# A change to a kernel

A Trainium2 kernel in raw Bass. Each change is traced through the code before it is run; then its result is given, and at the end why.

## The inputs

From the reference program:

~~~python
D_MODEL = 1024
BATCH = 1
SEQ = 256
DEPTH = 2
N_MIXERS = 2
N_MAMBA = (DEPTH + 1) // 2
N_MOBA = DEPTH // 2
SSM_EXPAND = 2
SSM_D_INNER = SSM_EXPAND * D_MODEL
SSM_HEAD_DIM = 64
SSM_HEADS = SSM_D_INNER // SSM_HEAD_DIM
SSM_GROUPS = 8
SSM_HEADS_PER_GROUP = SSM_HEADS // SSM_GROUPS
SSM_STATE = 128
SSM_CONV = 4
SSM_CHUNK = 256
SSM_CONV_DIM = SSM_D_INNER + 2 * SSM_GROUPS * SSM_STATE
SSM_IN_DIM = SSM_D_INNER + SSM_CONV_DIM + SSM_HEADS
ATTN_HEAD_DIM = 64
ATTN_HEADS = D_MODEL // ATTN_HEAD_DIM
MOBA_BLOCK = 256
MOBA_TOPK = 3
MOBA_Q_CHUNK = 16
ALIBI_MAX_BIAS = 8.0
D_FF = 2816
RMS_EPS = 1e-6
N_A_LAYERS = (DEPTH + 1) // 2
N_B_LAYERS = DEPTH // 2
Q_BLOCK = 128
SB_HEADS = 16
SB_HEAD_DIM = D_MODEL // SB_HEADS
DSA_HEADS = 16
DSA_LATENT = 128
DSA_V_DIM = D_MODEL // DSA_HEADS
IDX_HEADS = 8
IDX_DIM = 64
TOPK_MAX = 256
DSA_IN = DSA_HEADS * DSA_LATENT + DSA_LATENT + IDX_HEADS * IDX_DIM + IDX_DIM + IDX_HEADS
NUM_BUCKETS = 32
MAX_DISTANCE = 128
CONV_W = 3
def setup_inputs(seed=0):
    out = dict(first_inputs(seed))
    for name, value in second_inputs(seed + 1).items():
        if name != "x":
            out[name + "_2"] = value
    return out
def setup_inputs(seed=0):
    import zlib
    import numpy as np
    out = dict(_drawn_inputs(seed))
    spreads = {}
    factors = {'ssm_conv_b': 6.287,
     'ssm_d': 5.198,
     'ssm_norm_w': 3.286,
     'ada_b_2': 3.425,
     'norm_mix_2': 3.035,
     'norm_ffn_2': 2.69,
     'dsa_q_norm_2': 8.0,
     'dsa_k_norm_2': 8.0,
     'ffn_conv_b_2': 8.0}
    for name, (base, spread) in spreads.items():
        noise = np.random.default_rng([zlib.crc32(name.encode()), seed]).standard_normal(out[name].shape)
        drawn = base * np.exp(spread * noise) if base else spread * noise
        out[name] = __import__('jax').numpy.asarray(drawn.astype(out[name].dtype))
    for name, factor in factors.items():
        out[name] = (out[name] * factor).astype(out[name].dtype)
    return out
~~~

## The kernel

This version passes the check below. Parts that the changes do not touch are left out, as marked.

~~~python
from contextlib import ExitStack
import numpy as np
import concourse.bass as bass
from concourse import mybir
F32 = mybir.dt.float32
F32R = mybir.dt.float32r
BF16 = mybir.dt.bfloat16
ALU = mybir.AluOpType
ACT = mybir.ActivationFunctionType
AX = mybir.AxisListType
P = 128
T = 256
D = 1024
KT = D // P
DFF = 2816
HD = 64
NFB = DFF // 256
# ... lines 18 to 21 left out
SIDE_WEIGHT = {"item": 18, "fold": 17, "gate": 13, "gate_fold": 12}
AHEAD = 2
NRAW = 6
NW = 3
# ... lines 26 to 30 left out
STAGES = ["ffn", "mamba", "ffn", "ffn", "moba", "ffn", "sb", "cffn", "dsa", "cffn"]
NJOB = len(STAGES)
RESCALED = 6
GROUP_HEADS = 4
GROUPS = {"ffn": NFB, "cffn": NFB, "mamba": 8, "moba": 4, "sb": 4, "dsa": 4}
NBLK = {"ffn": 3 * NFB, "cffn": 3 * NFB, "mamba": 32, "moba": 16, "sb": 16, "dsa": 15}
# ... lines 37 to 95 left out
def side_table():
    table = {}
    for st in MODS_OF:
        work = side_list(st)
        total, at = sum(SIDE_WEIGHT[w[0]] for w in work), 0
# ... lines 101 to 107 left out
class Plan:
    def __init__(self, stages):
        self.stages = stages
        self.first = [sum(NBLK[k] for k in stages[:st]) for st in range(len(stages))]
        self.nblk = sum(NBLK[k] for k in stages)
        self.base, self.tally = {}, {}
        total = {}
        for st, kind in enumerate(stages):
            for name, n in self.steps(st, kind).items():
                self.base.setdefault(name, {})[st] = total.get(name, 0)
                total[name] = total.get(name, 0) + n
            for name in total:
                self.base[name].setdefault(st, total[name])
        for name in total:
            for st in range(len(stages)):
                self.base[name].setdefault(st, 0)
            self.base[name][len(stages)] = total[name]
        self.total = total
    def steps(self, st, kind):
# ... lines 127 to 132 stand in the diff
            out |= {"silu": g, "mul": g, "ahi": g, "alo": g}
        if kind == "cffn":
            out |= {"cid": 2 * g, "tap1": 2 * g, "tap2": 2 * g}
        if kind == "mamba":
            out |= {"dtr": 1, "dtc": 1, "dtp": 1, "dta": 12, "dtx": 4, "acp": 1, "acv": 3, "sq0": 1, "cid": 2 * g, "tap": 6 * g,
                    "sil": 3 * g, "acg": g, "xt": g, "cb": g, "br": 4 * g, "xdt": g, "cbs": g, "dx": g,
                    "dec": 4 * g, "wv": 4 * g, "yc": g, "y1": g, "zw": g, "yz": g, "ysq": g, "yn": g, "yac": g,
                    "ahi": g, "alo": g, "rs2p": 1, "rs2": 2, "xr": 8}
        if kind in ("moba", "sb", "dsa"):
            out |= {"sc": 4 * g, "qev": g, "lg": 4 * g, "ptp": 4 * g, "ptc": 4 * g, "pv": 2 * g,
                    "ahi": 2 * g, "alo": 2 * g}
        if kind in ("moba", "sb"):
# ... lines 145 to 154 left out
class Steps:
    def __init__(self, eng, plan, sems):
        self.eng, self.plan, self.sems = eng, plan, sems
# ... lines 158 to 163 left out
    def inc(self, name, ins):
        ins.then_inc(self.sems[name], 1)
        self.plan.tally[name] = self.plan.tally.get(name, 0) + self.trips
        return ins
    def wait(self, name, st, i=0, a=0, b=0):
        v = self.plan.base[name][st] + b + 1
        v = i * a + v if a else v
        if isinstance(v, int) and v <= 0:
            return
        self.eng.wait_ge(self.sems[name], v)
    def block(self, st, i=0, a=0, b=0):
        return self.plan.first[st] + b + i * a
def build(nc, weights, mods, params, consts, xin, out, stages=None):
    stages = stages or STAGES
    plan = Plan(stages)
    NST = len(stages)
    with ExitStack() as ctx:
        def sb(name, shape, dt=F32):
            return ctx.enter_context(nc.sbuf_tensor(name, shape, dt))
        raw = [sb(f"raw{s}", [P, 2048]) for s in range(NRAW)]
        w_hi = [sb(f"w_hi{s}", [P, 2048], F32R) for s in range(NW)]
        w_lo = [sb(f"w_lo{s}", [P, 2048], F32R) for s in range(NW)]
# ... lines 186 to 192 left out
        work3 = work[:, :].rearrange("p (k t) -> p k t", k=KT)
        modws = sb("modws", [P, 6144])
        modw = [modws[:, 1536 * s:1536 * (s + 1)] for s in range(4)]
        macc = sb("macc", [P, 3072])
        modv = sb("modv", [P, NJOB, 24])
# ... lines 198 to 203 left out
        cact = sb("cact", [P, NJOB * 8])
        rstd = sb("rstd", [P, T])
        sel = sb("sel", [64, 512], F32R)
        acg = sb("acg", [64, 384], F32R)[:, :]
        a_hi = sb("a_hi", [P, 2, T], F32R)
        a_lo = sb("a_lo", [P, 2, T], F32R)
        z_hi, z_lo = h_hi[:, 0:2, :], h_lo[:, 0:2, :]
        mix = sb("mix", [P, 6144])
        first_mod = [mix[:, 2048 * n:2048 * n + 2048] for n in range(3)] + [modws[:, 0:2048]]
        gatew = mix[:, 2048:6144].rearrange("p (a n) -> p a n", a=4)
        turned = [mix[:, 2048:3584], mix[:, 3584:5120]]
        gacc, gtr = work[:, 0:1024], work[:, 1024:2048]
        gfold = sb("gfold", [P, 32])[:, :]
        bank = [ctx.enter_context(nc.psum_tensor(f"bank{n}", [P, 512], F32)) for n in range(8)]
        scratch = nc.dram_tensor("scratch", (16, 384), F32, kind="Internal").ap()
# ... lines 219 to 225 stand in the diff
        s_modw = [sem(f"modw{s}") for s in range(4)]
        s_in, s_c, s_head, s_par, s_ones, s_con = (sem(n) for n in ("in", "c", "head", "par", "ones", "con"))
        s_out, s_rel, s_bias, s_raw_half = (sem(n) for n in ("out", "relst", "bias", "raw_half"))
        s_late_mod = [sem(f"late_mod{n}") for n in range(4)]
        def view(off, *dims):
            n = int(np.prod(dims))
            v = mix[:, off:off + n]
            if len(dims) == 2:
                v = v.rearrange("p (a b) -> p a b", a=dims[0])
            if len(dims) == 3:
                v = v.rearrange("p (a b c) -> p a b c", a=dims[0], b=dims[1])
# ... lines 237 to 240 left out
        def con_(name, rows=P):
            o, w = CONSTS[name]
            return con[0:rows, o:o + w]
        ident_b, below_b, above_b = conb[:, 0:P], conb[:, P:2 * P], conb[:, 2 * P:3 * P]
        eps_c, eps128_c, one_c = small[:, 0:1], small[:, 1:2], small[:, 2:3]
        def acc(m):
            return bank[m // 2][:, (m % 2) * T:(m % 2 + 1) * T]
        sq2 = view(0, KT, T)
        rstd2 = mix[:, 2048:2304]
# ... lines 250 to 258 left out
        sqa = view(3840, 2, T)
# ... lines 260 to 266 left out
        Q = view(0, 4, T)
        KB = view(1024, 2, T)
# ... lines 269 to 271 left out
        S = work[:, 0:1536].rearrange("p (h c) -> p h c", h=4)
# ... lines 273 to 280 left out
        bias = view(3584, 4, T)
# ... lines 282 to 287 left out
        block = ctx.enter_context(nc.Block())
        @block.sync
        def _(eng):
            k = Steps(eng, plan, sems)
            for n in range(KT - 2):
                if n >= 4:
                    eng.wait_ge(sems["mo"], n - 3)
                eng.dma_start(first_mod[n % 4], mods[n][:, 0:2048]).then_inc(s_mo[n % 4], 16)
# ... lines 296 to 299 left out
            for n, (chunk, c) in enumerate(LATE_MODS):
                eng.wait_ge(sems["mo"], chunk - 3)
                eng.dma_start(first_mod[chunk % 4][:, c], mods[chunk][:, c]).then_inc(s_late_mod[n], 16)
            def load(g):
                if g < plan.nblk:
                    if g >= NRAW:
                        eng.wait_ge(sems["wlo"], g - NRAW + 1)
                    if g == 0:
                        eng.dma_start(raw[0][:, 0:1024], weights[0][:, 0:1024]).then_inc(s_raw_half, 16)
                        eng.dma_start(raw[0][:, 1024:2048], weights[0][:, 1024:2048]).then_inc(s_raw[0], 16)
                        return
                    eng.dma_start(raw[g % NRAW][:, :], weights[g]).then_inc(s_raw[g % NRAW], 16)
            def load_mod(q):
                if q < 16 * (NST - 1):
                    if q < 4:
                        eng.wait_ge(sems["mo"], 11)
                    else:
                        eng.wait_ge(sems["macc"], q - 3)
                    half = q % 2
                    eng.dma_start(modw[q % 4], mods[KT + q // 2][:, half * 1536:(half + 1) * 1536]).then_inc(s_modw[q % 4], 16)
# ... lines 320 to 333 left out
            for m in range(KT):
                eng.wait_ge(sems["xup"], plan.base["xup"][NST - 1] + m + 1)
# ... lines 336 to 338 left out
        def _(eng):
            k = Steps(eng, plan, sems)
# ... lines 341 to 344 left out
            def first_split():
                eng.wait_ge(s_raw_half, 16)
                eng.activation(w_hi[0][:, 0:1024], raw[0][:, 0:1024], ACT.Copy).then_inc(sems["half"], 1)
                eng.wait_ge(s_raw[0], 16)
                eng.activation(w_hi[0][:, 1024:2048], raw[0][:, 1024:2048], ACT.Copy).then_inc(sems["whi"], 1)
            def mixer_constants():
# ... lines 351 to 357 left out
                eng.activation(ws_hi[:, :], par_("wsmall"), ACT.Copy).then_inc(sems["const"], 1)
            def gate_weights(rnd):
                if rnd:
                    eng.wait_ge(sems["go"], 4)
                else:
                    eng.wait_ge(sems["mo"], 9)
                for n in range(4):
                    eng.dma_start(gatew[:, n, :], mods[4 * rnd + n][:, 2048:3072]).then_inc(s_gate, 16)
            def split(st, i=0, a=0, b=0):
                g = k.block(st, i, a, b + AHEAD)
                if g >= plan.nblk:
                    return
                eng.wait_ge(s_raw[g % NRAW], 16 * (g // NRAW) + 16)
                if g >= NW:
                    eng.wait_ge(sems["blk"], g - NW + 1)
                eng.activation(w_hi[g % NW][:, :], raw[g % NRAW][:, :], ACT.Copy).then_inc(sems["whi"], 1)
            def rs(out_, in_, scale, eps, name, st, i=0, a=0, b=0):
                k.inc(name[0], eng.activation(out_, in_, ACT.Ln, bias=eps, scale=scale))
                k.wait(name[0], st, i, a, b)
                return k.inc(name[1], eng.activation(out_, out_, ACT.Exp, scale=-0.5))
            def norm(st):
                eng.preload_act_table_set(EXP_LN)
                final = st == RESCALED
                for m in range(KT):
                    if st:
                        k.wait("xup", st - 1, b=m)
                    elif m == 0:
                        eng.wait_ge(s_in, 16)
                    k.inc("sq", eng.activation(work3[:, m, :], x[:, m, :], ACT.Square))
                    if final:
                        k.inc("sq", eng.activation(sq2[:, m, :], x[:, m, :], ACT.Square, scale=par_("gfin", m, 1)))
# ... lines 389 to 396 stand in the diff
                    k.wait("t", st, b=m)
                    k.inc("hhi", eng.activation(h_hi[:, m, :], work3[:, m, :], ACT.Identity,
                                                bias=modv[:, st, m:m + 1]))
                if st == 0:
                    split(0, b=1 - AHEAD)
                    gate_weights(0)
            def ffn(st):
                def gate(i, a, b):
                    split(st, i, a, b)
                    eng.wait_ge(sems["blk"], k.block(st, i, a, b) + 1)
                    k.wait("mul", st, i, 1, -1)
                    k.inc("silu", eng.activation(sg, bank[4][:, :].rearrange("p (a t) -> p a t", a=2), ACT.Silu))
                def up(i, a, b):
                    split(st, i, a, b)
                def down(i, a, b):
                    split(st, i, a, b)
                    hi(i, a, b)
                def hi(i, a, b):
                    final = i == NFB - 1
                    if (a or b) and not final:
                        eng.wait_ge(sems["blk"], k.block(st, i, a, b) + 1)
# ... lines 418 to 431 left out
            def cffn(st):
# ... lines 433 to 435 left out
                def taps(i, up):
                    b, dst = bank[5 if up else 4], cu if up else cg
                    k.wait("mul", st, i, 1, -1)
                    for m in range(2):
                        t = 22 * up + m
                        ins = eng.activation(dst[:, m, :], b[:, m * T:(m + 1) * T], ACT.Identity,
                                             scale=cw(i, t, 2), bias=cw(i, t, 3))
                    k.inc("cid", ins)
                def gate(i, a, b):
                    split(st, i, a, b)
                    eng.wait_ge(sems["blk"], k.block(st, i, a, b) + 1)
                    taps(i, 0)
                def up(i, a, b):
# ... lines 449 to 451 left out
                    eng.wait_ge(sems["blk"], k.block(st, i, a, b) + 1)
                    taps(i, 1)
                def hi(i, a, b):
                    final = i == NFB - 1
                    if (a or b) and not final:
                        eng.wait_ge(sems["blk"], k.block(st, i, a, b) + 1)
# ... lines 458 to 470 left out
            def done(st, i, a, b):
                eng.wait_ge(sems["blk"], k.block(st, i, a, b) + 1)
            def mamba(st):
# ... lines 474 to 500 left out
                def body(i, a, b):
                    more = i > 0
# ... lines 503 to 544 left out
            def heads(st, kind):
                n = GROUPS[kind]
                scale = 0.125 if kind == "moba" else 1.0
                def softmax(i, h):
# ... lines 549 to 559 left out
                    for c0, c1, tt in ((0, 128, 0), (128, 384, 1)):
                        ins = eng.activation(S[:, h, c0:c1], S[:, h, c0:c1], ACT.Exp, scale=scale,
                                             bias=nmx[:, 2 * h + tt:2 * h + tt + 1],
                                             accum_out=sums[:, 2 * h + tt:2 * h + tt + 1])
                    k.inc("ex", ins)
                def normalise(i, h):
# ... lines 566 to 568 left out
                    for c0, c1, tt in ((0, 128, 0), (128, 384, 1)):
                        ins = eng.activation(S[:, h, c0:c1], S[:, h, c0:c1], ACT.Copy,
                                             scale=rcp[:, 2 * h + tt:2 * h + tt + 1])
# ... lines 572 to 592 left out
                def evac(name, dst, b, sc=1.0):
                    return k.inc(name, eng.activation(dst, b[:, :].rearrange("p (a t) -> p a t", a=2), ACT.Copy,
                                                      scale=sc))
                def load_bias(i):
                    if i > 0:
                        k.wait("lg", st, i, 4, -1)
                    eng.dma_start(bias, biases[:, 4 * i:4 * i + 4, :]).then_inc(s_bias, 16)
# ... lines 600 to 674 left out
            def sparse_front(st):
                two = dict(a=2)
# ... lines 677 to 703 left out
            programs = {"ffn": ffn, "cffn": cffn, "mamba": mamba, "moba": lambda st: heads(st, "moba"),
                        "sb": lambda st: heads(st, "sb"), "dsa": lambda st: heads(st, "dsa")}
            for st, kind in enumerate(stages):
# ... lines 707 to 710 left out
        @block.vector
        def _(eng):
            k = Steps(eng, plan, sems)
            eng.memset(eps_c, EPS)
            eng.memset(eps128_c, EPS * P)
            eng.memset(one_c, 1.0)
            def mixer_constants():
                eng.wait_ge(s_con, 16)
                eng.tensor_scalar(below_b, con_("tri"), 1.0, -NEG, ALU.subtract, ALU.mult).then_inc(sems["late"], 1)
                eng.wait_ge(sems["const"], 1)
                eng.tensor_tensor(ws_lo[:, :], par_("wsmall"), ws_hi[:, :], ALU.subtract).then_inc(sems["late"], 1)
            def split(st, i=0, a=0, b=0):
                g = k.block(st, i, a, b + AHEAD)
                if g >= plan.nblk:
                    return
# ... lines 726 to 731 stand in the diff
                    ins = eng.tensor_tensor(w_lo[0][:, c], raw[0][:, c], w_hi[0][:, c], ALU.subtract)
                ins.then_inc(sems["wlo"], 1)
            def fold(j, n):
                if n == 0:
                    eng.wait_ge(sems["macc"], 16 * j)
                half, w = n % 2, 1536
                flat = turned[half]
                c, f = slice(w * half, w * half + w), slice(w // 32 * half, w // 32 * (half + 1))
                if n < 2:
                    k.inc("fold", eng.transpose(flat, macc[:, c]))
                else:
                    k.wait("fold", j, b=n - 2)
                    k.inc("fold", eng.tensor_reduce(folded[j % 3][:, f],
                                                    flat.rearrange("p (b c) -> p b c", c=32), AX.X, ALU.add))
            def gather(st, n, step):
                for kind, what in SIDE.get((st, n, step), ()):
                    if kind == "item":
                        item(what)
                    elif kind == "fold":
                        fold(*what)
                    elif kind == "gate":
                        first_gate(what)
                    else:
                        first_gate_fold(what)
            def item(q):
                m, c = macc[:, 1536 * (q % 2):1536 * (q % 2 + 1)], cact[:, KT + q // 2:KT + q // 2 + 1]
                eng.wait_ge(s_modw[q % 4], 16 * (q // 4) + 16)
                if q % 16 < 2:
                    if q < 2:
                        k.wait("mods", 0)
                    else:
                        k.wait("fold", q // 16, b=q % 2)
                    ins = eng.tensor_scalar(m, modw[q % 4], c, None, ALU.mult)
                else:
                    eng.wait_ge(sems["macc"], q - 1)
                    ins = eng.scalar_tensor_tensor(out=m, in0=modw[q % 4], scalar=c, in1=m,
                                                   op0=ALU.mult, op1=ALU.add)
                ins.then_inc(sems["macc"], 1)
            def first_gate(n):
# ... lines 771 to 773 left out
                else:
                    eng.wait_ge(sems["go"], n)
                    ins = eng.scalar_tensor_tensor(out=gacc, in0=gatew[:, n % 4, :], scalar=cact[:, n:n + 1],
                                                   in1=gacc, op0=ALU.mult, op1=ALU.add)
                ins.then_inc(sems["go"], 1)
            def first_gate_fold(n):
                eng.wait_ge(sems["go"], KT + n)
                if n == 0:
                    eng.transpose(gtr, gacc).then_inc(sems["go"], 1)
                else:
                    eng.tensor_reduce(gfold, gtr.rearrange("p (b c) -> p b c", c=32), AX.X,
                                      ALU.add).then_inc(sems["go"], 1)
            def tiles(st, c0, c1, at):
                sums = bank[7][:, at:at + 4 * (c1 - c0)].rearrange("p (c j) -> p c j", j=4)
                for j in range(4):
                    r = slice(32 * j, 32 * j + 32)
                    ins = eng.tensor_tensor(modv[r, st, c0:c1], sums[r, :, j],
                                            par_("modb", 24 * st + c0, c1 - c0)[r, :], ALU.add)
                return ins
            def modulation(st):
                k.wait("mods", st)
                mv = modv[:, st, :]
                if st:
                    ins = tiles(st, 0, 24, 0)
                else:
                    eng.wait_ge(s_head, 16)
                    ins = eng.tensor_tensor(mv[:, 0:16], bank[7][:, 0:16], par_("modb", 0, 16), ALU.add)
                ins.then_inc(sems["xst"], 1)
                eng.wait_ge(sems["xst"], 2 * st + 1)
                if st and stages[st] == "ffn":
                    eng.tensor_scalar(mv[:, 16:24], mv[:, 16:24], 0.5, None, ALU.mult)
                eng.tensor_scalar(gs[:, st, :], mv[:, 8:16], 1.0, None, ALU.add).then_inc(sems["xst"], 1)
                eng.wait_ge(sems["xst"], 2 * st + 2)
# ... lines 807 to 816 stand in the diff
                    k.wait("rstd", st, b=1)
                    k.wait("ms2", st, b=2)
                    r = rstd2
                    k.inc("ms2", eng.tensor_tensor(r, r, rstd[:, :], ALU.mult))
                    k.wait("ms2", st, b=3)
                k.wait("modv", st)
                for m in range(KT):
                    k.inc("t", eng.scalar_tensor_tensor(out=work3[:, m, :], in0=x[:, m, :],
                                                        scalar=gs[:, st, m:m + 1], in1=r,
                                                        op0=ALU.mult, op1=ALU.mult))
                for m in range(KT):
                    k.wait("hhi", st, b=m)
# ... lines 829 to 834 stand in the diff
                            out=x[:, m, :], in0=x[:, m, :], scalar=par_("gfin", m, 1), in1=rstd[:, :],
                            op0=ALU.mult, op1=ALU.mult))
                if st == 0:
                    split(0, b=-1)
            def residual(st):
                if st == 0:
                    eng.wait_ge(sems["gmods"], 1)
                    tiles(0, 16, 24, 96).then_inc(sems["go"], 1)
                    eng.wait_ge(sems["go"], KT + 3)
                    eng.tensor_scalar(modv[:, 0, 16:24], modv[:, 0, 16:24], 0.5, None,
                                      ALU.mult).then_inc(sems["go"], 1)
                    eng.wait_ge(sems["go"], KT + 4)
# ... lines 847 to 860 stand in the diff
                    for m in two:
                        if token:
                            k.wait("xr", st, b=m)
# ... lines 864 to 869 stand in the diff
                def up(i, a, b):
                    split(st, i, a, b)
                    eng.wait_ge(sems["blk"], k.block(st, i, a, b) + 1)
                    k.wait("silu", st, i, 1, 0)
                    k.wait("alo", st, i, 1, -1)
                    k.inc("mul", eng.tensor_tensor(act, sg, bank[5][:, :].rearrange("p (a t) -> p a t", a=2),
                                                   ALU.mult))
                def lo(i):
                    final = i == NFB - 1
                    k.wait("ahi", st, i, 1, 0)
                    k.inc("alo", eng.tensor_tensor(z_lo if final else a_lo[:, :, :], act,
                                                   z_hi if final else a_hi[:, :, :], ALU.subtract))
                def down(i, a, b):
                    split(st, i, a, b)
                    lo(i)
                gate(0, 0, 0)
                up(0, 0, 1)
                lo(0)
# ... lines 888 to 896 left out
            def cffn(st):
# ... lines 898 to 915 left out
                def up(i, a, b):
# ... lines 917 to 919 left out
                    k.wait("alo", st, i, 1, -1)
                    k.wait("tap2", st, i, 2, 1)
                    k.inc("mul", eng.tensor_tensor(act, sg, cu, ALU.mult))
                def lo(i):
                    final = i == NFB - 1
                    k.wait("ahi", st, i, 1, 0)
                    k.inc("alo", eng.tensor_tensor(z_lo if final else a_lo[:, :, :], act,
                                                   z_hi if final else a_hi[:, :, :], ALU.subtract))
# ... lines 928 to 940 left out
            def mamba(st):
                two = dict(a=2)
# ... lines 943 to 973 left out
                def cum():
# ... lines 975 to 980 left out
                    lo = slice(32, 64)
# ... lines 982 to 1008 left out
                def gate_z(i):
                    k.wait("sil", st, i, 3, -1)
                    k.wait("alo", st, i, 1, -2)
# ... lines 1012 to 1020 left out
                def lo(i):
                    k.wait("ahi", st, i, 1, -1)
                    k.inc("alo", eng.tensor_tensor(a_lo[:, :, :], yn, a_hi[:, :, :], ALU.subtract))
# ... lines 1024 to 1027 left out
                def body(i, a, b):
                    more = i > 0
# ... lines 1030 to 1076 left out
            def heads(st, kind):
                n = GROUPS[kind]
                scale = 0.125 if kind == "moba" else 1.0
# ... lines 1080 to 1122 left out
                def out_lo(i, p):
                    k.wait("ahi", st, i, 2, p - 2)
                    b = bank[5 if kind == "dsa" else 4]
                    k.inc("alo", eng.tensor_tensor(a_lo[:, p, :], b[:, p * T:(p + 1) * T], a_hi[:, p, :],
                                                   ALU.subtract))
# ... lines 1128 to 1209 left out
            eng.wait_ge(sems["cact"], 1)
            for n in range(KT - 2):
# ... lines 1212 to 1214 left out
                else:
                    eng.wait_ge(sems["mo"], n)
                    ins = eng.scalar_tensor_tensor(out=macc[:, 0:2048], in0=first_mod[n % 4], scalar=cact[:, n:n + 1],
                                                   in1=macc[:, 0:2048], op0=ALU.mult, op1=ALU.add)
                ins.then_inc(sems["mo"], 1)
            for n, (chunk, cols) in enumerate(LATE_MODS):
                eng.wait_ge(s_late_mod[n], 16)
                eng.wait_ge(sems["mo"], KT - 2 + n)
                for c in (slice(512, 1024), slice(0, 512)) if n == 3 else (cols,):
                    eng.scalar_tensor_tensor(out=macc[:, c], in0=first_mod[chunk % 4][:, c],
                                             scalar=cact[:, chunk:chunk + 1], in1=macc[:, c],
                                             op0=ALU.mult, op1=ALU.add).then_inc(sems["mo"], 1)
            first_split()
            modulation(0)
            for st, kind in enumerate(stages):
                norm(st)
                programs[kind](st)
                if st + 1 < NST:
                    modulation(st + 1)
                residual(st)
        @block.tensor
# ... lines 1236 to 1242 stand in the diff
                eng.matmul(dst, ah, bh, start=start, stop=False, skip_group_check=skip)
                eng.matmul(dst, ah, bl, start=False, stop=False, skip_group_check=skip)
                return eng.matmul(dst, al, bh, start=False, stop=stop, skip_group_check=skip)
            def gemm(dst, st, i=0, a=0, b=0, tokens=False, first=False, between=None):
                hi, lo = [w.rearrange("p (k n) -> p k n", k=KT) for w in begin(st, i, a, b)]
                both = [(m, slice(m * P, (m + 1) * P), dst[:, m * T:(m + 1) * T]) for m in range(2)]
                if first:
                    for kk in range(KT):
                        k.wait("hhi", st, b=kk)
                        for m, part, d in both:
                            eng.matmul(d, hi[:, kk, part], h_hi[:, kk, :], start=kk == m == 0, stop=False,
                                       skip_group_check=True)
                            eng.matmul(d, lo[:, kk, part], h_hi[:, kk, :], start=False, stop=False,
                                       skip_group_check=True)
                    for kk in range(KT):
                        k.wait("hlo", st, b=kk)
                        for m, part, d in both:
                            mm = eng.matmul(d, hi[:, kk, part], h_lo[:, kk, :], start=False, stop=kk == KT - 1,
                                            skip_group_check=True)
                else:
                    for m, part, d in both:
# ... lines 1264 to 1269 stand in the diff
                            else:
                                mm = three(d, hi[:, kk, part], lo[:, kk, part], h_hi[:, kk, :], h_lo[:, kk, :],
                                           kk == 0, kk == KT - 1)
                mm.then_inc(sems["blk"], 1)
            def gemm_out(st, i=0, a=0, b=0, ready=None, fresh=False):
                hi, lo = [w.rearrange("p (k n) -> p k n", k=2) for w in begin(st, i, a, b)]
                for kk in range(2):
                    ready(kk)
                    for m in range(KT):
                        part = slice(m * P, (m + 1) * P)
                        mm = three(acc(m), hi[:, kk, part], lo[:, kk, part], a_hi[:, kk, :], a_lo[:, kk, :],
                                   fresh and kk == m % 2 == 0, False, True)
                mm.then_inc(sems["blk"], 1)
            def first_modulation():
                for n in [*range(8, 16), *range(4, 8), *range(4)]:
                    eng.wait_ge(sems["mo"], 8 if n >= 8 else 10 if n >= 4 else 11)
                    mm = eng.matmul(bank[7][:, n:n + 1], macc[:, n * P:(n + 1) * P], con_("ones")[:, 0:1],
                                    start=True, stop=True)
                k.inc("mods", mm)
            def modulation(st):
                k.wait("fold", st, b=3)
                k.wait("modv", st - 1)
                k.inc("mods", eng.matmul(bank[7][:, 0:96], con_("fold"), folded[st % 3][:, 0:96], start=True, stop=True))
            def squares(st, pair):
                final = st == RESCALED
                for m in (2 * pair, 2 * pair + 1):
                    for r in range(2 if final else 1):
                        k.wait("sq", st, b=(2 * m + r) if final else m)
                        mm = eng.matmul(bank[6][:, r * T:(r + 1) * T], con_("ones"), (sq2 if r else work3)[:, m, :],
# ... lines 1299 to 1304 stand in the diff
                        squares(0, pair)
                    first_modulation()
            def ffn(st):
                kind = stages[st]
                free4, per4, free5, per5 = ("silu", 1, "mul", 1) if kind == "ffn" else ("tap2", 2, "tap2", 2)
                def gate(i, a, b, first=False):
                    if not first:
                        k.wait(free4, st, i, per4, -per4)
                    gemm(bank[4], st, i, a, b, first=first)
                def up(i, a, b, first=False):
                    if not first:
                        k.wait(free5, st, i, per5, -1)
                    gemm(bank[5], st, i, a, b)
                def down(i, a, b, fresh=False):
                    gemm_out(st, i, a, b, lambda kk: k.wait("alo", st, i, 1, -1) if kk == 0 else None, fresh)
# ... lines 1320 to 1332 left out
                last(st, lambda: k.wait("alo", st, b=n))
            def last(st, ready):
                hi, lo = [w.rearrange("p (k n) -> p k n", k=2) for w in begin(st, 0, 0, NBLK[stages[st]] - 1)]
                ready()
                ffn = stages[st] in ("ffn", "cffn")
                ahi, alo = (z_hi, z_lo) if ffn else (a_hi, a_lo)
                more = st + 1 < NST
                if st == 0:
                    eng.wait_ge(sems["const"], 1)
                    eng.wait_ge(sems["late"], 2)
                    eng.wait_ge(sems["go"], KT + 2)
                    eng.matmul(bank[7][:, 96:128], con_("fold"), gfold, start=True,
# ... lines 1345 to 1363 stand in the diff
            def mamba(st):
                def timestep():
                    k.wait("rstd", st)
                    for kk in range(KT):
                        ws = slice(40 * kk, 40 * kk + 32)
                        mm = three(bank[6][0:32, 0:T], ws_hi[:, ws], ws_lo[:, ws], h_hi[:, kk, :], h_lo[:, kk, :],
                                   kk == 0, kk == KT - 1)
                    k.inc("dtr", mm)
                def timestep_columns():
                    k.wait("dtc", st)
                    for tt in range(2):
                        mm = eng.transpose(bank[6][:, T + 32 * tt:T + 32 * tt + 32], dtrow[:, tt * P:(tt + 1) * P],
                                           con_("ident")[0:32, 0:32])
                    k.inc("dtp", mm)
                tri, ones = con_("tri"), con_("ones")
                def cum():
# ... lines 1380 to 1382 left out
                    eng.matmul(bank[6][:, T + 32:T + 64], ones, d0, start=True, stop=False)
# ... lines 1384 to 1388 left out
                def rows(i, off, h, free):
                    free()
                    b = bank[6 + h % 2]
                    eng.matmul(b[:, 0:384], sel[:, h * P:(h + 1) * P], acg, start=True, stop=False,
                               skip_group_check=True)
# ... lines 1394 to 1396 left out
                def parts(i):
                    k.wait("sil", st, i, 3, 0)
                    for m in range(2):
                        for tt in range(2):
                            mm = eng.transpose(bank[4][:, tt * T + m * P:tt * T + (m + 1) * P],
# ... lines 1402 to 1415 left out
                def y_out(i):
                    k.wait("dec", st, i, 4, -2)
                    k.wait("xdt", st, i, 1, -1)
                    for h in range(4):
# ... lines 1420 to 1423 left out
                        mm = eng.matmul(bank[6][rows_, c0 + P:c0 + T], xdt[:, 1, ch], S[:, h, T:384],
                                        start=False, stop=True)
                    k.inc("yc", mm)
                def body(i, a, b):
                    more = i > 0
# ... lines 1429 to 1443 left out
                    if more:
                        gemm_out(st, i, a, b + 3, lambda kk: k.wait("alo", st, i, 1, -1) if kk == 0 else None, i == 1)
# ... lines 1446 to 1456 left out
                last(st, lambda: k.wait("alo", st, b=n - 1))
            def heads(st, kind):
                n = GROUPS[kind]
                def scores(i):
# ... lines 1461 to 1468 left out
                    else:
                        k.wait(*free[7][:1], st, i, *free[7][1:])
                        for h in range(4):
                            if h % 2 == 0:
                                k.wait("qsq", st, i, 2, h // 2)
                            for tt in range(2):
                                q2 = qsq[h // 2][:, (h % 2) * T + tt * P:(h % 2) * T + (tt + 1) * P]
                                mm = eng.matmul(bank[7][:, 2 * h + tt:2 * h + tt + 1], q2, con_("ones")[:, 0:1],
                                                start=True, stop=True)
                        k.inc("qss", mm)
                    for h in range(4):
# ... lines 1480 to 1482 left out
                        if kind == "moba":
                            eng.matmul(b[:, 0:P], Q[r, m, 0:P], KB[r, m, 0:P], start=True, stop=True)
                            mm = eng.matmul(b[:, P:384], Q[r, m, P:T], KB[r, m, :], start=True, stop=True)
                        elif kind == "sb":
                            eng.matmul(b[:, 0:T], KB[r, m, 0:P], Q[r, m, :], start=True, stop=True)
                            mm = eng.matmul(b[:, T:384], KB[r, m, P:T], Q[r, m, P:T], start=True, stop=True)
                        else:
# ... lines 1490 to 1493 left out
                            eng.matmul(b[:, 0:P], Q[:, h, 0:P], kn[:, 0:P], start=True, stop=False,
                                       skip_group_check=True)
# ... lines 1496 to 1498 left out
                            mm = eng.matmul(b[:, 0:384], ident_b, maskb, start=False, stop=True,
                                            skip_group_check=True)
                        k.inc("sc", mm)
                def turn(i, h):
# ... lines 1503 to 1509 left out
                    if kind == "sb":
                        keep, triL = LK[:, h, :], con_("triL")
                        eng.matmul(b[:, 0:T], triL, keep[:, 0:T], start=True, stop=False, skip_group_check=True)
                        eng.matmul(b[:, P:T], con_("ones"), keep[:, T:384], start=False, stop=False,
                                   skip_group_check=True)
                        eng.matmul(b[:, T:384], triL, keep[:, T:384], start=False, stop=False, skip_group_check=True)
                        diag = b[:, :].rearrange("p (a b c) -> p a b c", a=2, b=2)[:, :, 0, :]
                        mm = eng.matmul(diag, ident_b, above_b.unsqueeze(1).to_broadcast([P, 2, P]),
                                        start=False, stop=True, skip_group_check=True)
                    else:
                        for c in range(3):
                            mm = eng.transpose(b[:, c * P:(c + 1) * P], S[:, h, c * P:(c + 1) * P], con_("ident"))
                    k.inc("ptp", mm)
                def values(i, p):
                    if kind != "dsa":
                        k.wait("vev", st, i, 1, -1)
                    if p and kind != "dsa":
                        k.wait("alo", st, i, 2, -2)
                    if p and kind == "dsa":
                        k.wait("ol", st, i, 2, -2)
                    for h in (2 * p, 2 * p + 1):
# ... lines 1531 to 1538 left out
                        mm = eng.matmul(d[:, P:T], v[1], pr[:, T:384], start=False, stop=True)
                    k.inc("pv", mm)
                def lift(i, p):
                    k.wait("ol", st, i, 2, p - 2)
                    k.wait("wu", st, i, 1, -1)
                    if p:
                        k.wait("alo", st, i, 2, -2)
                    for j in range(2):
                        h = 2 * p + j
                        mm = eng.matmul(bank[5][HD * j:HD * j + HD, p * T:(p + 1) * T], wu[:, h * HD:(h + 1) * HD],
                                        OL[:, j, :], start=True, stop=True)
                    k.inc("olc", mm)
                def body(i, a, b, more):
# ... lines 1552 to 1575 left out
                    if more:
                        gemm_out(st, i, a, b + (2 if kind == "dsa" else 3),
                                 lambda kk: k.wait("alo", st, i, 2, kk - 2), i == 1)
# ... lines 1579 to 1599 left out
                last(st, lambda: k.wait("alo", st, b=2 * n - 1))
            def sparse_front(st):
                gemm(bank[4], st, b=0, first=True)
                k.wait("modv", st)
                for kk in range(KT):
                    ws = slice(40 * kk + 32, 40 * kk + 40)
                    mm = three(bank[6][0:8, 0:T], ws_hi[:, ws], ws_lo[:, ws], h_hi[:, kk, :], h_lo[:, kk, :],
# ... lines 1607 to 1611 left out
                for n in (1, 2):
# ... lines 1613 to 1615 left out
                    if n == 1:
                        k.wait("wic", st)
                        for tt in range(2):
                            mm = eng.transpose(bank[6][:, T + 8 * tt:T + 8 * tt + 8], wirow[:, tt * P:(tt + 1) * P],
# ... lines 1620 to 1625 left out
                for tt in range(2):
                    mm = eng.transpose(bank[7][:, tt * P:(tt + 1) * P], latT[:, tt * P:(tt + 1) * P], con_("ident"))
# ... lines 1628 to 1644 left out
def pack(inp):
# ... lines 1646 to 1667 left out
    def mamba():
# ... lines 1669 to 1689 left out
    mods = np.concatenate([f["mod_w"].reshape(6, D, 3 * D),
                           f["ada_w_2"].reshape(2, D, 2, 3 * D).transpose(0, 2, 1, 3).reshape(4, D, 3 * D)])
    mods = mods.reshape(NJOB * KT, P, 3 * D)
# ... lines 1693 to 1708 left out
    order = [t for g in range(8) for t in (2 * g, 2 * g + 1, 16 + g, 24 + g)]
# ... lines 1710 to 1732 left out
~~~

## The check

Each version is built for the chip and then run in the instruction-level simulator with its race detector on. The run must end, and the outputs must be finite and agree with the reference within bounds. A version can fail by a data race, a semaphore race, a deadlock, NaN or inf, wrong values, a read of memory that it has not written, or a refusal by the build. The simulator fills memory that was never written with NaN and refuses most reads of bytes that still belong to an earlier tile. The race detector takes semaphore waits and drains, with what follows from them, as order. Queue order serves between TensorE's matmuls and transposes, except in the row-tile case below; on another engine it does not order a compute instruction's write after an earlier compute instruction's read, whatever the distance. It also counts as data races, when nothing orders them, two engines on one PSUM bank and 32-partition quadrant, reads included; two matmuls from different row tiles of one tiling mode into one bank and quadrant; and two Pool instructions in which different Q7 cores both read or both write the same 16 partitions, the cores being counted from each operand's start partition. A wait on an engine's compute instruction covers its earlier compute instructions. Most reads of SBUF or PSUM bytes last written under another tensor's name are refused, padding included.

## Change 1, to the kernel above

~~~diff
--- before.py
+++ after.py
@@ -127,6 +127,8 @@
         g = GROUPS[kind]
         out = {"fold": 4 if st else 0, "mods": 1, "modv": 1, "pair": 3, "xup": 8, "sq": 8, "ss": 1, "ln": 1, "rstd": 1,
                "t": 8, "hhi": 8, "hlo": 8, "ahi": 0, "alo": 0}
+        if st and self.stages[st - 1] != "mamba":
+            out |= {"sqa": 4 if st == RESCALED else 3}
         if st == RESCALED:
             out |= {"sq": 16, "ln": 2, "rstd": 2, "ms2": 4, "xfin": 8}
         if kind in ("ffn", "cffn"):
@@ -219,7 +221,7 @@
         biases = nc.dram_tensor("biases", (P, 16, T), F32, kind="Internal").ap()
         def sem(name):
             return ctx.enter_context(nc.semaphore("s_" + name))
-        sems = {n: sem(n) for n in list(plan.total) + ["blk", "whi", "wlo", "macc", "const", "cact", "xst", "late", "mo", "go", "gmods", "half"]}
+        sems = {n: sem(n) for n in list(plan.total) + ["blk", "whi", "wlo", "macc", "const", "cact", "xst", "late", "mo", "go", "gmods", "half", "part"]}
         s_raw = [sem(f"raw{s}") for s in range(NRAW)]
         s_mo = [sem(f"mo{s}") for s in range(4)]
         s_gate = sem("gatew")
@@ -389,8 +391,13 @@
                 if st == 0:
                     first_split()
                 k.wait("ss", st)
-                rs(rstd[:, :], bank[6][:, 0:T], 1.0 / D, eps_c, ("ln", "rstd"), st)
-                if final:
+                if not final:
+                    rs(rstd[:, :], bank[6][:, 0:T], 1.0 / D, eps_c, ("ln", "rstd"), st)
+                else:
+                    k.inc("ln", eng.activation(rstd[:, :], bank[6][:, 0:T], ACT.Ln, bias=eps_c, scale=1.0 / D))
+                    k.wait("ln", st)
+                    k.inc("ms2", eng.activation(rstd2, rstd[:, :], ACT.Exp, scale=-1.0))
+                    k.inc("rstd", eng.activation(rstd[:, :], rstd[:, :], ACT.Exp, scale=-0.5))
                     k.wait("ms2", st, b=1)
                     rs(rstd2, rstd2, 1.0 / D, eps_c, ("ln", "rstd"), st, b=1)
                 for m in range(KT):
@@ -726,6 +733,11 @@
                 eng.wait_ge(sems["whi"], g + 1)
                 eng.tensor_tensor(w_lo[g % NW][:, :], raw[g % NRAW][:, :], w_hi[g % NW][:, :],
                                   ALU.subtract).then_inc(sems["wlo"], 1)
+            def late_split(st, part):
+                g, c = plan.first[st] + 1, (slice(0, 1536), slice(1536, 2048))[part]
+                eng.wait_ge(sems["whi"], g + 1)
+                eng.tensor_tensor(w_lo[g % NW][:, c], raw[g % NRAW][:, c], w_hi[g % NW][:, c],
+                                  ALU.subtract).then_inc(sems[("part", "wlo")[part]], 1)
             def first_split():
                 for sem_, c in (("half", slice(0, 1024)), ("whi", slice(1024, 2048))):
                     eng.wait_ge(sems[sem_], 1)
@@ -807,10 +819,10 @@
                 k.inc("modv", eng.tensor_tensor(gs[:, st, :], gs[:, st, :], par_("g", 8 * st, 8), ALU.mult))
             def norm(st):
                 final = st == RESCALED
-                k.wait("rstd", st)
                 r = rstd[:, :]
-                if final:
-                    k.inc("ms2", eng.tensor_tensor(rstd2, rstd[:, :], rstd[:, :], ALU.mult))
+                if not final:
+                    k.wait("rstd", st)
+                else:
                     k.wait("ms2", st)
                     k.inc("ms2", eng.tensor_tensor(rstd2, rstd2, bank[6][:, T:2 * T], ALU.mult))
                     k.inc("ms2", eng.tensor_tensor(gs[:, st, :], gs[:, st, :], par_("gfin"), ALU.mult))
@@ -829,6 +841,8 @@
                     k.inc("hlo", eng.scalar_tensor_tensor(
                         out=h_lo[:, m, :], in0=work3[:, m, :], scalar=modv[:, st, m:m + 1],
                         in1=h_hi[:, m, :], op0=ALU.add, op1=ALU.subtract))
+                if st:
+                    late_split(st, 1)
                 if final:
                     for m in range(KT):
                         k.inc("xfin", eng.scalar_tensor_tensor(
@@ -847,14 +861,27 @@
                 token = stages[st] == "mamba"
                 if token:
                     k.wait("rs2", st, b=1)
-                for pair in range(4):
-                    if pair == 2:
-                        split(st, b=NBLK[stages[st]] - 1)
-                    if pair < 3:
-                        k.wait("pair", st, b=pair)
+                nxt = st + 1
+                summed = nxt < NST and not token
+                final = nxt == RESCALED
+                def add_squares(m, other):
+                    for r in range(2 if final else 1):
+                        if other - m == 1:
+                            k.wait("sq", nxt, b=2 * other + r if final else other)
+                        else:
+                            k.wait("sqa", nxt, b=1)
+                        s = sq2 if r else work3
+                        k.inc("sqa", eng.tensor_tensor(s[:, m, :], s[:, m, :], s[:, other, :], ALU.add))
+                for two in ((0, 1), (2, 3), (4, 5), (6, 7)):
+                    if summed and two[0] == (6 if final else 4):
+                        add_squares(0, 1)
+                    if summed and two[0] == 6 and not final:
+                        add_squares(2, 3)
+                        add_squares(0, 2)
+                    if two[0] < 6:
+                        k.wait("pair", st, b=two[0] // 2)
                     else:
                         eng.wait_ge(sems["blk"], plan.first[st] + NBLK[stages[st]])
-                    two = (2 * pair, 2 * pair + 1)
                     if token:
                         for m in two:
                             k.inc("xr", eng.tensor_tensor(work3[:, m, :], acc(m), r2, ALU.mult))
@@ -864,6 +891,10 @@
                         k.inc("xup", eng.scalar_tensor_tensor(
                             out=x[:, m, :], in0=work3[:, m, :] if token else acc(m),
                             scalar=modv[:, st, 16 + m:17 + m], in1=x[:, m, :], op0=ALU.mult, op1=ALU.add))
+                if summed and final:
+                    add_squares(2, 3)
+                if nxt < NST:
+                    late_split(nxt, 0)
             def ffn(st):
                 def gate(i, a, b):
                     split(st, i, a, b)
@@ -1236,7 +1267,10 @@
         def _(eng):
             k = Steps(eng, plan, sems)
             def begin(st, i, a, b):
-                eng.wait_ge(sems["wlo"], k.block(st, i, a, b) + 1)
+                if st and isinstance(i, int) and i == 0 and b == 1:
+                    eng.wait_ge(sems["part"], st)
+                else:
+                    eng.wait_ge(sems["wlo"], k.block(st, i, a, b) + 1)
                 s = k.block(st, 0 if a % NW == 0 else i, a, b) % NW
                 return [w[s][:, :] for w in (w_hi, w_lo)]
             def three(dst, ah, al, bh, bl, start, stop, skip=False):
@@ -1264,6 +1298,8 @@
                         if m and between:
                             between()
                         for kk in range(KT):
+                            if m == 0 and kk == 6 and st and isinstance(i, int) and i == 0 and b == 1:
+                                eng.wait_ge(sems["wlo"], k.block(st, b=1) + 1)
                             if tokens:
                                 mm = three(d, h_hi[:, kk, part], h_lo[:, kk, part], hi[:, kk, :], lo[:, kk, :],
                                            kk == 0, kk == KT - 1)
@@ -1299,6 +1335,20 @@
                                         start=m == r == 0, stop=m == KT - 1, skip_group_check=True)
                 if pair == 3:
                     k.inc("ss", mm)
+            def summed_squares(st):
+                kinds = 2 if st == RESCALED else 1
+                order = [(0, 0), (2, 1), 4, 5, 6, 7] if kinds == 2 else [4, 5, (0, 2), 6, 7]
+                for n, what in enumerate(order):
+                    for r in range(kinds):
+                        if isinstance(what, tuple):
+                            m, b = what
+                            k.wait("sqa", st, b=2 * b + r if kinds == 2 else b)
+                        else:
+                            m = what
+                            k.wait("sq", st, b=2 * m + r if kinds == 2 else m)
+                        mm = eng.matmul(bank[6][:, r * T:(r + 1) * T], con_("ones"), (sq2 if r else work3)[:, m, :],
+                                        start=n == r == 0, stop=n == len(order) - 1, skip_group_check=True)
+                k.inc("ss", mm)
             def norm(st):
                 if st == 0:
                     for pair in range(4):
@@ -1345,19 +1395,21 @@
                                stop=True).then_inc(sems["gmods"], 1)
                 if more:
                     modulation(st + 1)
-                for pair in range(4):
-                    if pair == 3 and more:
+                token = stages[st] == "mamba"
+                for m in range(KT):
+                    if m == 6 and more and token:
                         squares(st + 1, 0)
-                    for m in (2 * pair, 2 * pair + 1):
-                        part = slice(m * P, (m + 1) * P)
-                        for kk in range(2):
-                            mm = three(acc(m), hi[:, kk, part], lo[:, kk, part], ahi[:, kk, :], alo[:, kk, :],
-                                       False, False, True)
-                    if pair < 3:
+                    part = slice(m * P, (m + 1) * P)
+                    for kk in range(2):
+                        mm = three(acc(m), hi[:, kk, part], lo[:, kk, part], ahi[:, kk, :], alo[:, kk, :],
+                                   False, False, True)
+                    if m in (1, 3, 5):
                         k.inc("pair", mm)
-                    else:
+                    elif m == 7:
                         mm.then_inc(sems["blk"], 1)
-                if more:
+                if more and not token:
+                    summed_squares(st + 1)
+                elif more:
                     squares(st + 1, 1)
                     squares(st + 1, 2)
                     squares(st + 1, 3)
~~~

### Trace

1. Hunks in order.
   - `steps`: adds `sqa`, 4 at stage 6, else 3, for stages after the first that do not follow mamba.
   - Semaphore list: adds `part`.
   - Scalar `norm`: at stage 6 the Ln is issued alone; `rstd2` now comes from a scalar Exp with scale -1.0, counted on `ms2`; then comes the in-place Exp on `rstd`.
   - Vector `late_split`: block first[st]+1 is split into columns 0:1536 (`part`) and 1536:2048 (`wlo`).
   - Vector `norm`: the rstd*rstd product is removed and the `rstd` wait is now non-final only; `late_split(st, 1)` follows the hlo ops.
   - Vector `residual`: the `split` at pair 2 is removed; `add_squares` on `work3`/`sq2` and `late_split(nxt, 0)` are added.
   - Tensor: `begin` waits `part` for block 1; `gemm` waits `wlo` at kk 6; `summed_squares` writes bank 6; `last` is reordered.

2. `sqa` counts. Stages: 0 ffn, 1 mamba, 2 ffn, 3 ffn, 4 moba, 5 ffn, 6 sb, 7 cffn, 8 dsa, 9 cffn. Stage 2 follows mamba and gets none. For an ordinary `nxt`, the calls are (0,1), (2,3), (0,2): three increments. For `nxt` = 6, the calls (0,1) and (2,3) run with r = 0, 1: four. Both match the plan.

3. Is the tree add ordered? (0,1) waits `sq` for tile 1, which covers tile 0 on the same scalar queue. (0,2) waits `sqa` with b=1, that is base+2, so both partial sums are complete. At stage 6 the wait is `b=2 * other + r`: for other=1 it is base+3 and base+4, the increments of `work3[1]` and `sq2[1]`. Tensor entries (0,0) and (2,1) wait for sqa base+1, +2, +3, +4; the ordinary entry (0,2) waits for base+3. Tiles 4 to 7 are read directly after their own `sq`. All eight squares enter once.

4. Could the vector wait on `sq` hang? In the ordinary case it has issued `xup` for tiles 0 to 3 before `add_squares(0, 1)`, and scalar `norm` needs only `xup` m for square m. For (2,3), tiles 0 to 5 are issued. At stage 6, (2,3) runs after all eight. No cycle appears.

5. Bank 6 in `summed_squares`. The first matmul has start true; the r=1 half starts with start false on columns T:2T. The Trainium skill's PSUM page says the first flagged matmul clears the written bits of the whole 2 KiB bank, so the r=1 matmul overwrites there. That gives the right sum.

6. Split of block 1. Removed: `split(st, b=NBLK-1)`, whose g is first[st] + NBLK - 1 + 2 = first[st+1] + 1. `late_split(nxt, 0)` uses the same g and the same `whi` g+1 wait. For nxt=1 it raises `part` to 1, and `begin` waits `part` ≥ st = 1; for nxt=9 it reaches 9. Columns 0:1536 are kk 0 to 5 at 256 columns each. At m=0, kk=6 the tensor queue waits `wlo` ≥ g+1, raised by `late_split(st, 1)`. Scalar `split` waits `blk` before writing `w_hi[g % NW]`, and `whi` passes that order on, so w_lo is free of block g-3.

7. Does any other i=0, b=1 call bypass the full wait? `last` uses b = NBLK-1, never 1. The printed first `up` in ffn is (0, 0, 1), a `gemm`. The body calls of mamba and heads are partly left out; nothing printed shows a bad one. `late_split(st, 1)` precedes the stage program's splits on the vector queue, so `wlo` still rises in block order, and the raw-slot reload waits on `wlo`, thus on the second part.

8. `ms2` at stage 6. Scalar increments to base+1; vector waits base+1, then makes base+2 (rstd2 times bank 6) and base+3 (gs). Scalar waits base+2 before the second `rs`; vector makes base+4 after `rstd` b=1. Total 4, as planned, and each increment follows the previous one. The vector read of bank 6 against the scalar Ln read of bank 6: the first Exp is issued after `k.wait("ln", st)`, so its `ms2` increment implies the Ln read has ended. No bank conflict.

9. The buffers of the three scalar instructions. Quoted:
   `k.inc("ms2", eng.activation(rstd2, rstd[:, :], ACT.Exp, scale=-1.0))`
   `k.inc("rstd", eng.activation(rstd[:, :], rstd[:, :], ACT.Exp, scale=-0.5))`
   The first reads all of `rstd` (128 x 256 fp32) and the second writes the same bytes. Is anything between them? No wait or drain stands there. The `ln` wait precedes both and does not cover the first Exp's read. The next wait, `k.wait("ms2", st, b=1)`, comes after the second Exp has been issued.

10. Does queue order close it? The skill calls the scalar queue strict FIFO, which is about issue; the check says that on an engine other than TensorE queue order does not order a write after an earlier read, whatever the distance. No other engine sits between the two Exps. The write of `rstd` is therefore unordered with the earlier read. In the old code the rstd*rstd read was on vector, after `k.wait("rstd", st)`, and nothing then wrote `rstd` in that stage, so the hazard is new.

11. Is it reached on every run? `final` is st == 6, stage sb, in the full STAGES list, so once per run. Values themselves would be sound: exp(-ln v) equals the square of v to the power -0.5.

12. Remaining reads. Vector at stage 6 later waits `rstd` b=1 (base+2), which covers the in-place Exp before `rstd` is multiplied. `gs` times gfin follows the modv write through xup, sq, ss and ms2. The `t` writes of `work3` follow the tensor and vector reads through `ss` and the rstd wait. The left-out tail lines of the stages do not touch this finding.

13. Forecast: the counters, tree sums and split weights close. The in-place Exp over `rstd` behind an unawaited scalar read of it at stage 6 does not, and it is met on every schedule. The race detector is expected to report a write after read on `rstd`.

Verdict before the run: it fails with a data race (chance of passing: 8 in 100).

### Result

The version passed the check. It also gave the right result on a Trainium2 chip.

## Why change 1 passed

A near version failed with a data race:

~~~text
PsumBankConflict: PSUM bank conflict (core 0): DVE READ(bank3) and the earlier PE WRITE(bank3) both use PSUM bank 3, partitions 0-31, and nothing orders them: the earlier instruction is PE instruction #1610 and engine DVE is only synchronized with PE instructions through #1604.
Prior Instruction I-7736 :  PE Matmult out=[dt.float32@bank3_set+256:[[512, 128], [1, 256]]] in=[dt.float32r@h_hi_set+256:[[2048, 128], [1, 256]], dt.float32r@w_lo2_set+1920:[[2048, 128], [1, 128]]] start_tensor_calc=False stop_tensor_calc=False tile_size=(128, 128) tile_position=(0, 0)  update:S[s_blk]++1
[cut]
~~~

From that version to this one:

~~~diff
--- before.py
+++ after.py
@@ -126,5 +126,5 @@
     def steps(self, st, kind):
         g = GROUPS[kind]
-        out = {"fold": 4 if st else 0, "mods": 1, "modv": 1, "pair": 4, "xup": 8, "sq": 8, "ss": 1, "ln": 1, "rstd": 1,
+        out = {"fold": 4 if st else 0, "mods": 1, "modv": 1, "pair": 3, "xup": 8, "sq": 8, "ss": 1, "ln": 1, "rstd": 1,
                "t": 8, "hhi": 8, "hlo": 8, "ahi": 0, "alo": 0}
         if st and self.stages[st - 1] != "mamba":
@@ -873,5 +873,5 @@
                         s = sq2 if r else work3
                         k.inc("sqa", eng.tensor_tensor(s[:, m, :], s[:, m, :], s[:, other, :], ALU.add))
-                for two in ((0, 1), (2, 3), (4, 5), (6,), (7,)):
+                for two in ((0, 1), (2, 3), (4, 5), (6, 7)):
                     if summed and two[0] == (6 if final else 4):
                         add_squares(0, 1)
@@ -879,5 +879,5 @@
                         add_squares(2, 3)
                         add_squares(0, 2)
-                    if two[0] < 7:
+                    if two[0] < 6:
                         k.wait("pair", st, b=two[0] // 2)
                     else:
@@ -1404,5 +1404,5 @@
                         mm = three(acc(m), hi[:, kk, part], lo[:, kk, part], ahi[:, kk, :], alo[:, kk, :],
                                    False, False, True)
-                    if m in (1, 3, 5, 6):
+                    if m in (1, 3, 5):
                         k.inc("pair", mm)
                     elif m == 7:
~~~

The easiest place to break is the last accumulator pair in `residual`. `acc(m)` lies in `bank[m // 2]`, so tiles 6 and 7 share bank 3 on all 128 partitions. In this version `if two[0] < 6:` sends pair (6, 7) to the `blk` wait on `plan.first[st] + NBLK[stages[st]]`, raised only by the m = 7 matmul. Pairs 0 to 2 wait for `pair` at m = 1, 3 and 5, each after its whole bank.

The near version read tile 6 alone after a fourth `pair` increment at m = 6. Each tile takes 2 × 3 = 6 matmuls. The message has DVE synchronized through #1604 and the conflicting write at #1610, exactly six later, at `bank3_set+256` with `S[s_blk]++1`: the last matmul of tile 7. The rule, from the check and the PSUM page, goes by bank and quadrant, so disjoint columns do not help.

The two scalar Exps on `rstd` drew no report. No printed wait separates them. Both run on one engine over the same elements in the same order, and ScalarE is strict FIFO by the TensorE page. Why the detector accepts the pair is not shown; likely it does not count this in-order, same-pattern pair.

The trace in hindsight. Step 13 went wrong, building on step 10: from "The write of `rstd` is therefore unordered with the earlier read" it took a report as expected. The buffers and the missing wait in step 9 are real, and the check's wording supports the reading, but the run did not report this pair. The trace took that wording to make a report nearly certain (8 in 100 to pass). It noted the strict FIFO queue and the shared bytes, but never weighed that both instructions walk identical 256-column patterns in the same order. The printed lines show that shape; they do not prove the detector's treatment of it.

No step visited the accumulator reads. Step 1 mentions `residual` without its wait `if two[0] < 6:`, and the regrouping in `last` was never counted: three `pair` increments, waits at b = 0, 1, 2, then `blk` for bank 3. That is where the near version failed. The counts in steps 2, 3, 6 and 8 hold.

To carry over. When a change regroups evacuation of PSUM accumulators, map each tile to its bank and check that the awaited matmul is the last one writing that bank and quadrant, not just that tile's columns, or that the later writes there wait for the read. Do not call a same-engine, same-pattern write after read certain to be reported on the wording of a rule alone when the later instruction works in place on those bytes, as the second Exp does on `rstd`.
